# A change to a kernel

A Trainium2 kernel in Tile. Each change is traced through the code before it is run; then its result is given, and at the end why.

## The inputs

From the reference program:

~~~python
D_MODEL = 2048
BATCH = 1
SEQ = 256
DEPTH = 1
CHUNK = 64
Q_BLOCK = 128
ATT_HEADS = 4
ATT_HEAD_DIM = 128
ATT_V_DIM = 2 * ATT_HEAD_DIM
ATT_WIDTH = ATT_HEADS * ATT_V_DIM
ROPE_THETA = 10000.0
CONV_CH = D_MODEL - ATT_WIDTH
CONV_WIDTH = 31
QK_COLS = ATT_HEADS * 2 * ATT_HEAD_DIM
IN_COLS = 2 * QK_COLS + ATT_WIDTH + 2 * CONV_CH
MIX_WIDTH = ATT_WIDTH + CONV_CH
FFN_HIDDEN = int(math.ceil(8 * D_MODEL / 3 / 256) * 256)
EPS = 1e-6
LN_EPS = 1e-5
kernel_name = "hybrid_diffattn_conformerconv_block"
_drawn_inputs = setup_inputs
def setup_inputs(seed: int = 0) -> dict:
    key = jax.random.key(seed)
    ks = jax.random.split(key, 20)
    f32 = jnp.float32
    L = DEPTH
    d = ATT_HEAD_DIM
    nrm = lambda k, shape, s: jax.random.normal(k, shape, f32) * s
    return {
        "x": jax.random.normal(ks[0], (BATCH, SEQ, D_MODEL), f32),
        "norm1_g": 1.0 + nrm(ks[1], (L, D_MODEL), 0.02),
        "w_in": nrm(ks[2], (L, D_MODEL, IN_COLS), D_MODEL ** -0.5),
        "q_norm_g": 1.0 + nrm(ks[3], (L, d), 0.02),
        "k_norm_g": 1.0 + nrm(ks[4], (L, d), 0.02),
        "lambda_q1": nrm(ks[5], (L, d), 0.1),
        "lambda_k1": nrm(ks[6], (L, d), 0.1),
        "lambda_q2": nrm(ks[7], (L, d), 0.1),
        "lambda_k2": nrm(ks[8], (L, d), 0.1),
        "subln_g": 1.0 + nrm(ks[9], (L, ATT_V_DIM), 0.02),
        "conv_w": nrm(ks[10], (L, CONV_WIDTH, 1, CONV_CH), CONV_WIDTH ** -0.5),
        "conv_b": nrm(ks[11], (L, CONV_CH), 0.02),
        "conv_ln_g": 1.0 + nrm(ks[12], (L, CONV_CH), 0.02),
        "conv_ln_b": nrm(ks[13], (L, CONV_CH), 0.02),
        "w_out": nrm(ks[14], (L, MIX_WIDTH, D_MODEL), MIX_WIDTH ** -0.5),
        "norm2_g": 1.0 + nrm(ks[15], (L, D_MODEL), 0.02),
        "w_gate": nrm(ks[16], (L, D_MODEL, FFN_HIDDEN), D_MODEL ** -0.5),
        "w_up": nrm(ks[17], (L, D_MODEL, FFN_HIDDEN), D_MODEL ** -0.5),
        "w_down": nrm(ks[18], (L, FFN_HIDDEN, D_MODEL), FFN_HIDDEN ** -0.5),
    }
def setup_inputs(seed=0):
    import zlib
    import numpy as np
    out = dict(_drawn_inputs(seed))
    spreads = {}
    factors = {'norm1_g': 2.857,
     'q_norm_g': 5.88,
     'k_norm_g': 5.66,
     'lambda_k2': 3.823,
     'subln_g': 5.333,
     'conv_b': 3.369,
     'conv_ln_g': 6.362,
     'conv_ln_b': 7.004,
     'norm2_g': 4.373}
    for name, (base, spread) in spreads.items():
        noise = np.random.default_rng([zlib.crc32(name.encode()), seed]).standard_normal(out[name].shape)
        drawn = base * np.exp(spread * noise) if base else spread * noise
        out[name] = __import__('jax').numpy.asarray(drawn.astype(out[name].dtype))
    for name, factor in factors.items():
        out[name] = (out[name] * factor).astype(out[name].dtype)
    return out
~~~

## The kernel

This version passes the check below. Lines that stand in the diff are not repeated here, as marked.

~~~python
import math
from collections import deque
from contextlib import ExitStack
import numpy as np
import concourse.bass as bass
import concourse.tile as tile
from concourse import mybir
from concourse.masks import make_identity
from concourse._compat import with_exitstack
F32 = mybir.dt.float32
F32R = mybir.dt.float32r
AF = mybir.ActivationFunctionType
ALU = mybir.AluOpType
AX = mybir.AxisListType
P = 128
D = 2048
S = 256
NM = S // P
CHUNK = 64
H = 4
DH = 128
E = 2 * DH
CC = 1024
NCT = CC // P
W = 31
FF = 5632
KD = D // P
N = 512
EPS = 1e-6
LN_EPS = 1e-5
LAMBDA_INIT = 0.8 - 0.6 * math.exp(0.0)
# ... lines 32 to 40 stand in the diff
    ang = np.arange(S, dtype=np.float32)[:, None] * inv[None, :].astype(np.float32)
    c, s = np.cos(ang), np.sin(ang)
    return np.ascontiguousarray(
        np.stack([np.concatenate([c, c], -1), np.concatenate([-s, s], -1)], 1).astype(np.float32)
    )
@with_exitstack
def tile_block(
    ctx: ExitStack,
    tc: tile.TileContext,
    x, norm1_g, w_in, q_norm_g, k_norm_g, lambda_q1, lambda_k1, lambda_q2, lambda_k2,
    subln_g, conv_w, conv_b, conv_ln_g, conv_ln_b, w_out, norm2_g, w_gate, w_up, w_down,
    rope, out,
):
    nc = tc.nc
    PSUM = bass.MemoryType.PSUM
    act, dve, pool, pe, sp = nc.scalar, nc.vector, nc.gpsimd, nc.tensor, nc.sync
    const = ctx.enter_context(tc.tile_pool(name="const", bufs=1))
    lhs = ctx.enter_context(tc.tile_pool(name="lhs", bufs=KD))
    wp = ctx.enter_context(tc.tile_pool(name="wp", bufs=4))
    small = ctx.enter_context(tc.tile_pool(name="small", bufs=4))
    prestack = ExitStack()
    pre = prestack.enter_context(tc.tile_pool(name="pre", bufs=2))
# ... lines 63 to 71 stand in the diff
    pool.memset(neghalf, -0.5)
    NR = KD + KD + 2 + 3 * NCT
    rows = const.tile([NR, P], F32, tag="rows", name="rows")
    r0 = 0
    at = {}
    for key, src, n in (
        ("g1", norm1_g, KD), ("g2", norm2_g, KD), ("sg", subln_g, 2),
        ("cb", conv_b, NCT), ("lg", conv_ln_g, NCT), ("lb", conv_ln_b, NCT),
    ):
        act.dma_start(out=rows[r0 : r0 + n, :], in_=src.rearrange("o (k p) -> (o k) p", p=P))
        at[key] = r0
        r0 += n
    cols = const.tile([P, NR], F32, tag="cols", name="cols")
    ps = aux_ps.tile([P, N], F32, tag="aux", name="ps_cols")
    pe.transpose(ps[:, :NR], rows, ident[:NR, :NR])
    act.copy(cols, ps[:, :NR])
    def col(key, k):
        return cols[:, at[key] + k : at[key] + k + 1]
    cw = const.tile([P, NCT, W], F32, tag="cw", name="cw")
    gcs = {}
    neg_lam = const.tile([P, 1], F32, tag="neg_lam", name="neg_lam")
    def late_constants():
        cw_rows = [pre.tile([W, N], F32, tag="va", name="cw_rows") for _ in range(CC // N)]
        for i in range(CC // N):
            pool.dma_start(out=cw_rows[i], in_=conv_w.rearrange("o w i c -> (o w i) c")[:, i * N : (i + 1) * N])
        rt = [pre.tile([P, 2, DH], F32, tag="pr", name="rt") for _ in range(NM)]
        gb = pre.tile([P, 2, DH], F32, tag="p1", name="gb")
        lamv = pre.tile([P, 4, DH], F32, tag="vb", name="lamv")
        for m in range(NM):
            pool.dma_start(out=rt[m], in_=rope[m * P : (m + 1) * P])
        for i, g in enumerate((q_norm_g, k_norm_g)):
            pool.dma_start(out=gb[:, i, :], in_=g.partition_broadcast(P).rearrange("p o d -> p (o d)"))
        for i, v in enumerate((lambda_q1, lambda_k1, lambda_q2, lambda_k2)):
            pool.dma_start(out=lamv[:, i, :], in_=v.partition_broadcast(P).rearrange("p o d -> p (o d)"))
        pw = aux_ps.tile([P, N], F32, tag="aux", name="ps_cw")
        for ct in range(NCT):
            pe.transpose(pw[:, ct * W : (ct + 1) * W], cw_rows[ct * P // N][:, ct * P % N : ct * P % N + P], ident[:W, :W])
        act.copy(cw.rearrange("p c w -> p (c w)"), pw[:, : NCT * W])
        pool.tensor_scalar(cols[:, at["sg"] : at["sg"] + 2], cols[:, at["sg"] : at["sg"] + 2],
                           1.0 - LAMBDA_INIT, 0.0, ALU.mult, ALU.add)
        pool.tensor_scalar(gb[:, 0, :], gb[:, 0, :], 1.0 / math.sqrt(DH), 0.0, ALU.mult, ALU.add)
        for i, key in enumerate("qk"):
            for m in range(NM):
                t = const.tile([P, 2, DH], F32, tag=f"gcs{key}{m}", name=f"gcs{key}{m}")
                pool.tensor_tensor(t[:, 0, :], rt[m][:, 0, :], gb[:, i, :], ALU.mult)
                hd = DH // 2
                pool.tensor_tensor(t[:, 1, :hd], rt[m][:, 1, :hd], gb[:, i, hd:], ALU.mult)
                pool.tensor_tensor(t[:, 1, hd:], rt[m][:, 1, hd:], gb[:, i, :hd], ALU.mult)
                gcs[key, m] = t
        lp = pre.tile([P, 2, DH], F32, tag="wt", name="lp")
        for i in range(2):
            pool.tensor_tensor(lp[:, i, :], lamv[:, 2 * i, :], lamv[:, 2 * i + 1, :], ALU.mult)
        ls = const.tile([P, 2], F32, tag="ls", name="ls")
        dve.tensor_reduce(ls, lp, AX.X, ALU.add)
        le = const.tile([P, 2], F32, tag="le", name="le")
        act.activation(le, ls, AF.Exp)
        pool.tensor_tensor(neg_lam, le[:, 1:2], le[:, 0:1], ALU.subtract)
        pool.tensor_scalar(neg_lam, neg_lam, 1.0, -LAMBDA_INIT, ALU.mult, ALU.add)
    def rsqrt_mean(dst, ss, n, eps):
        k = dst.shape[-1]
        t = small.tile([P, 8], F32, tag="rsq", name="rsq")
        pool.tensor_scalar(t[:, :k], ss, 1.0 / n, eps, ALU.mult, ALU.add)
        pool.tensor_tensor(dst, t[:, :k], neghalf[:, :k], ALU.pow)
    def lhs_pair(pfx, k):
        hi = lhs.tile([P, S], F32R, tag="lhi", name=f"{pfx}hi{k}")
        lo = lhs.tile([P, S], F32R, tag="llo", name=f"{pfx}lo{k}")
        return hi, lo
    def split_scaled(pair, src, scale):
# ... lines 140 to 172 stand in the diff
        ks = list(ks)
        bkey = bkey if bkey is not None else ("b", len(chunks))
        for i in range(0, len(ks), NK):
            part = ks[i : i + NK]
# ... lines 177 to 260 stand in the diff
        if k == 0:
            dve.tensor_scalar(y[:, ct, :], src, wk, col("cb", ct), ALU.mult, ALU.add)
# ... lines 263 to 285 stand in the diff
            r = small.tile([P, 1], F32, tag="lnr", name="lnr")
            rsqrt_mean(r, mv[:, 1:2], 1.0, LN_EPS)
# ... lines 288 to 304 stand in the diff
                    lo = pre.tile([P, S], F32R, tag="mclo", name=f"mclo{ct}", bufs=NCT)
# ... lines 306 to 321 stand in the diff
                square_sum(ps[m][:, j * DH : (j + 1) * DH], ss[:, j : j + 1], scale=rstd1[m])
# ... lines 323 to 331 stand in the diff
            hd = DH // 2
            bc = lambda ap, n: ap.unsqueeze(1).to_broadcast([P, G, n])
            dve.tensor_tensor(t1, qn, bc(tab[:, 0, :], DH), ALU.mult)
# ... lines 335 to 348 stand in the diff
            for c in range(2):
# ... lines 350 to 355 stand in the diff
            pr = pre.tile([P, 2, S], F32, tag="pr", name="pr")
            sm = small.tile([P, 2], F32, tag="sm", name="sm")
# ... lines 358 to 372 stand in the diff
        pe.transpose(pt[:, 2, :], wts[1][:, P:], ident)
# ... lines 374 to 395 stand in the diff
                pe.transpose(pt[:, e, m * P : (m + 1) * P], atts[m][:, e * P : (e + 1) * P], ident)
        for e in range(2):
# ... lines 398 to 407 stand in the diff
    def out_done(n, ps):
# ... lines 409 to 414 stand in the diff
            for m in range(NM):
# ... lines 416 to 442 stand in the diff
                for m in range(NM):
                    c = (2 * t + i) * P
                    pe.transpose(pt[:, i, m * P : (m + 1) * P], aa[m][:, c : c + P], ident)
            hi = fp.tile([P, 2, S], F32R, tag="ahi", name="ahi", bufs=FGROUPS[0] * 2)
            lo = fp.tile([P, 2, S], F32R, tag="alo", name="alo", bufs=FGROUPS[0] * 2)
            act.copy(hi, pt)
# ... lines 449 to 483 stand in the diff
            block(w_gate, j * N, range(KD), fh, silu_done)
            block(w_up, j * N, range(KD), fh, lambda ps, j=j: up_done(j, ps))
# ... lines 486 to 498 stand in the diff
    "lambda_k2", "subln_g", "conv_w", "conv_b", "conv_ln_g", "conv_ln_b", "w_out", "norm2_g",
    "w_gate", "w_up", "w_down",
]
_FLAT = {"x": (S, D), "w_in": (D, 5120), "w_out": (D, D), "w_gate": (D, FF), "w_up": (D, FF), "w_down": (FF, D)}
def kernel(**inputs):
    import concourse.bacc as _bacc
    from concourse.bass_utils import run_bass_kernel_spmd as _run
    nc = _bacc.Bacc("TRN2", target_bir_lowering=False, num_devices=1)
    arrays, args = {}, []
    given = {name: np.asarray(inputs[name]) for name in _INS}
    given["rope"] = rope_constants()
    for name, a in given.items():
        a = np.ascontiguousarray(a.reshape(_FLAT.get(name, a.shape)))
# ... lines 512 to 518 stand in the diff
~~~

## The check

Each version is built for the chip and then run in the instruction-level simulator with its race detector on. The run must end, and the outputs must be finite and agree with the reference within bounds. A version can fail by a data race, a semaphore race, a deadlock, NaN or inf, wrong values, a read of memory that it has not written, or a refusal by the build. The simulator fills memory that was never written with NaN and refuses most reads of bytes that still belong to an earlier tile. Tile gives a tile its slot at its first write; tiles of one tag take their slots in the order in which the code first writes them, while other ready work may be reordered; a deadlock over slots is found when the kernel is built.

## Change 1, to the kernel above

~~~diff
--- before.py
+++ after.py
@@ -32,9 +32,13 @@
 THETA = 10000.0
 MASKED = -3.0e38
 NK = 2
+DEBUG = 1
 AHEAD = 3
-KTILE_US = 1.28
-TAP_US = 0.337
+RAW_BUFS = 5
+HL_BUFS = 4
+KTILE_US = 1.29
+TAP_US = 0.396
+LO_US = 0.568
 FGROUPS = (6, 5)
 def rope_constants():
     inv = np.float32(THETA) ** (-np.arange(0, DH, 2, dtype=np.float32) / np.float32(DH))
@@ -63,9 +67,6 @@
     acc_ps = ctx.enter_context(tc.tile_pool(name="acc", bufs=4, space=PSUM))
     aux_ps = ctx.enter_context(tc.tile_pool(name="aux", bufs=4, space=PSUM))
     h = [const.tile([P, D], F32, tag=f"h{m}", name=f"h{m}") for m in range(NM)]
-    def load_x(c):
-        for m in range(NM):
-            sp.dma_start(out=h[m][:, c * N : (c + 1) * N], in_=x[m * P : (m + 1) * P, c * N : (c + 1) * N])
     ident = const.tile([P, P], F32, tag="ident", name="ident")
     make_identity(nc, ident)
     neghalf = const.tile([P, 8], F32, tag="neghalf", name="neghalf")
@@ -140,33 +141,23 @@
         hi, lo = pair
         act.activation(hi, src, AF.Copy, scale=scale)
         dve.scalar_tensor_tensor(lo, src, scale, hi.bitcast(F32), ALU.mult, ALU.subtract)
+    running = []
+    def start(gen):
+        running.append(gen)
+    def resume():
+        for g in list(running):
+            if next(g, StopIteration) is StopIteration:
+                running.remove(g)
     side = deque()
     credit = [0.0]
     def spend(us):
         credit[0] -= us
     def run_side():
-        credit[0] = min(credit[0] + NK * KTILE_US, NK * KTILE_US)
+        credit[0] = min(credit[0] + KTILE_US, KTILE_US)
         while side and credit[0] > 0:
             us, fn = side.popleft()
             spend(us)
             fn()
-    def drain_side():
-        print('left', len(side))
-        while side:
-            side.popleft()[1]()
-    def split_chunk(w, k0, nk, c0):
-        raw = wp.tile([P, NK, N], F32, tag="raw", name="raw", bufs=5)
-        parts = [(c0, N)] if isinstance(c0, int) else c0
-        o = 0
-        for c, n in parts:
-            sp.dma_start(out=raw[:, :nk, o : o + n],
-                         in_=w[k0 * P : (k0 + nk) * P, c : c + n].rearrange("(k p) n -> p k n", p=P))
-            o += n
-        hi = wp.tile([P, NK, N], F32R, tag="whi", name="whi")
-        lo = wp.tile([P, NK, N], F32R, tag="wlo", name="wlo")
-        act.copy(hi[:, :nk, :], raw[:, :nk, :])
-        dve.tensor_tensor(lo[:, :nk, :], raw[:, :nk, :], hi[:, :nk, :].bitcast(F32), ALU.subtract)
-        return hi, lo
     chunks = []
     before = {}
     def block(w, c0, ks, xs, done=None, bkey=None, first=True, last=True):
@@ -177,84 +168,118 @@
             end = i + NK >= len(ks)
             chunks.append(dict(w=w, k0=part[0], nk=len(part), c0=c0, xs=xs, bkey=bkey,
                                first=first and i == 0, last=last and end, done=done if end else None))
+    def split_chunk(w, k0, nk, c0, **_):
+        raw = wp.tile([P, NK, N], F32, tag="raw", name="raw", bufs=RAW_BUFS)
+        parts = [(c0, N)] if isinstance(c0, int) else c0
+        o = 0
+        for c, n in parts:
+            sp.dma_start(out=raw[:, :nk, o : o + n],
+                         in_=w[k0 * P : (k0 + nk) * P, c : c + n].rearrange("(k p) n -> p k n", p=P))
+            o += n
+        hi = wp.tile([P, NK, N], F32R, tag="whi", name="whi", bufs=HL_BUFS)
+        lo = wp.tile([P, NK, N], F32R, tag="wlo", name="wlo", bufs=HL_BUFS)
+        act.copy(hi[:, :nk, :], raw[:, :nk, :])
+        dve.tensor_tensor(lo[:, :nk, :], raw[:, :nk, :], hi[:, :nk, :].bitcast(F32), ALU.subtract)
+        spend(LO_US * nk)
+        return hi, lo
+    def operand(xs, k):
+        while (pair := xs(k)) is None:
+            if DEBUG: print("late", k, len(side))
+            while side:
+                side.popleft()[1]()
+            resume()
+        return pair
     accs = {}
+    def multiply(c, hi, lo):
+        key = c["bkey"]
+        if c["first"]:
+            accs[key] = [acc_ps.tile([P, N], F32, tag="acc", name="acc") for _ in range(NM)]
+        ps = accs[key]
+        for j in range(c["nk"]):
+            xhi, xlo = operand(c["xs"], c["k0"] + j)
+            st = c["first"] and j == 0
+            en = c["last"] and j == c["nk"] - 1
+            for m in range(NM):
+                ms = slice(m * P, (m + 1) * P)
+                pe.matmul(ps[m], xhi[:, ms], hi[:, j, :], start=st, stop=False)
+                pe.matmul(ps[m], xhi[:, ms], lo[:, j, :], start=False, stop=False)
+                pe.matmul(ps[m], xlo[:, ms], hi[:, j, :], start=False, stop=en)
+            resume()
+            run_side()
+        if c["done"]:
+            start(c["done"](ps))
     def run_chunks():
         ready = deque()
         n = len(chunks)
-        for i in range(n + AHEAD):
-            if i in before:
-                before[i]()
-            if i < n:
-                c = chunks[i]
-                ready.append(split_chunk(c["w"], c["k0"], c["nk"], c["c0"]))
-            if i < AHEAD:
-                continue
-            c = chunks[i - AHEAD]
-            hi, lo = ready.popleft()
-            key = c["bkey"]
-            if c["first"]:
-                accs[key] = [acc_ps.tile([P, N], F32, tag="acc", name="acc") for _ in range(NM)]
-            ps = accs[key]
-            for j in range(c["nk"]):
-                xhi, xlo = c["xs"](c["k0"] + j)
-                for m in range(NM):
-                    ms = slice(m * P, (m + 1) * P)
-                    st = c["first"] and j == 0
-                    en = c["last"] and j == c["nk"] - 1
-                    pe.matmul(ps[m], xhi[:, ms], hi[:, j, :], start=st, stop=False)
-                    pe.matmul(ps[m], xhi[:, ms], lo[:, j, :], start=False, stop=False)
-                    pe.matmul(ps[m], xlo[:, ms], hi[:, j, :], start=False, stop=en)
-            if c["done"]:
-                c["done"](ps)
-            spend(NK * 0.6)
-            run_side()
+        i = 0
+        for t in range(n):
+            while i < min(n, t + 1 + lead(t)):
+                if i in before:
+                    before[i]()
+                ready.append(split_chunk(**chunks[i]))
+                i += 1
+            multiply(chunks[t], *ready.popleft())
+        while running:
+            resume()
     xT = {}
     rstd1 = [const.tile([P, 1], F32, tag=f"rstd1_{m}", name=f"rstd1_{m}") for m in range(NM)]
-    ss1 = [small.tile([P, D // N], F32, tag=f"ss1_{m}", name=f"ss1_{m}", bufs=1) for m in range(NM)]
+    ss1 = [small.tile([P, KD // NK], F32, tag=f"ss1_{m}", name=f"ss1_{m}", bufs=1) for m in range(NM)]
     def square_sum(src, accum, **kw):
         junk = pre.tile([P, N], F32, tag="junk", name="junk", bufs=1)
         act.activation(junk[:, : src.shape[-1]], src, AF.Square, accum_out=accum, **kw)
+    def x_load(c):
+        cs = slice(c * NK * P, (c + 1) * NK * P)
+        for m in range(NM):
+            sp.dma_start(out=h[m][:, cs], in_=x[m * P : (m + 1) * P, cs])
     def x_chunk(c):
-        load_x(c)
-        for k in range(c * N // P, (c + 1) * N // P):
+        for k in range(c * NK, (c + 1) * NK):
             ps = aux_ps.tile([P, N], F32, tag="aux", name="ps_x")
             for m in range(NM):
                 pe.transpose(ps[:, m * P : (m + 1) * P], h[m][:, k * P : (k + 1) * P], ident)
             xT[k] = lhs_pair("x", k)
             split_scaled(xT[k], ps[:, :S], col("g1", k))
-        for m in range(NM):
-            square_sum(h[m][:, c * N : (c + 1) * N], ss1[m][:, c : c + 1])
-    def x_norm():
+    def x_squares():
+        for c in range(KD // NK):
+            for m in range(NM):
+                square_sum(h[m][:, c * NK * P : (c + 1) * NK * P], ss1[m][:, c : c + 1])
+            if c % 2:
+                yield
         for m in range(NM):
             ss = small.tile([P, 1], F32, tag="ss1", name="ss1")
             dve.tensor_reduce(ss, ss1[m], AX.X, ALU.add)
             rsqrt_mean(rstd1[m], ss, D, EPS)
     NB = N // P
+    HN = N // 2
     upad = [pre.tile([P, NB, S + W - 1], F32, tag=f"upad{b}", name=f"upad{b}", bufs=1) for b in range(CC // N)]
     for b in range(CC // N):
         pool.memset(upad[b][:, :, : W - 1], 0.0)
     y = pre.tile([P, NCT, S], F32, tag="y", name="y", bufs=1)
-    HN = N // 2
     def glu_done(b, ps):
+        yield
+        sig = []
+        for m in range(NM):
+            sig.append(pre.tile([P, HN], F32, tag="sig", name="sig"))
+            act.activation(sig[m], ps[m][:, :HN], AF.Sigmoid, scale=rstd1[m])
+        yield
         us = []
         for m in range(NM):
-            sig = pre.tile([P, HN], F32, tag="sig", name="sig")
-            act.activation(sig, ps[m][:, :HN], AF.Sigmoid, scale=rstd1[m])
             u = pre.tile([P, HN], F32, tag="u", name="u")
-            dve.scalar_tensor_tensor(u, ps[m][:, HN:], rstd1[m], sig, ALU.mult, ALU.mult)
+            dve.scalar_tensor_tensor(u, ps[m][:, HN:], rstd1[m], sig[m], ALU.mult, ALU.mult)
             us.append(u)
+        spend(0.7)
+        yield
         pt = aux_ps.tile([P, 2, S], F32, tag="aux", name="ps_u")
         for j in range(2):
             for m in range(NM):
                 pe.transpose(pt[:, j, m * P : (m + 1) * P], us[m][:, j * P : (j + 1) * P], ident)
         c0 = 2 * b
         act.copy(upad[c0 // NB][:, c0 % NB : c0 % NB + 2, W - 1 :], pt)
-        spend(0.7)
+        yield
         for k in range(W):
             for ct in (c0, c0 + 1):
                 side.append((TAP_US, lambda k=k, ct=ct: tap(k, ct)))
         if b % 2:
-            side.append((1.2, lambda: conv_back(b // 2)))
+            side.append((0.0, lambda: start(conv_back(b // 2))))
     def tap(k, ct):
         src = upad[ct // NB][:, ct % NB, k : k + S]
         wk = cw[:, ct, k : k + 1]
@@ -263,23 +288,27 @@
         else:
             dve.scalar_tensor_tensor(y[:, ct, :], src, wk, y[:, ct, :], ALU.mult, ALU.add)
     ytok = {}
-    stats = {}
-    def conv_back(b):
-        for m in range(NM):
-            pt = aux_ps.tile([P, N], F32, tag="aux", name="ps_y")
-            for i in range(N // P):
-                pe.transpose(pt[:, i * P : (i + 1) * P], y[:, b * (N // P) + i, m * P : (m + 1) * P], ident)
-            if m not in stats:
-                stats[m] = pre.tile([P, 2, dve.BN_STATS_DIM], F32, tag=f"stats{m}", name=f"stats{m}", bufs=1)
-            dve.bn_stats(stats[m][:, b, :], pt)
-            yt = upad[b].rearrange("p c s -> p (c s)")[:, m * N : (m + 1) * N]
-            act.copy(yt, pt)
-            ytok[m, b] = yt
-        if b == 1:
-            layer_norm()
+    stats = [small.tile([P, 2, dve.BN_STATS_DIM], F32, tag=f"stats{m}", name=f"stats{m}", bufs=1) for m in range(NM)]
     mixc = {}
     mixa = {}
-    def layer_norm():
+    def conv_back(b):
+        pts = []
+        for m in range(NM):
+            pt = aux_ps.tile([P, N], F32, tag="aux", name="ps_y")
+            for i in range(NB):
+                pe.transpose(pt[:, i * P : (i + 1) * P], y[:, b * NB + i, m * P : (m + 1) * P], ident)
+            pts.append(pt)
+        yield
+        for m in range(NM):
+            dve.bn_stats(stats[m][:, b, :], pts[m])
+            yt = upad[b].rearrange("p c s -> p (c s)")[:, m * N : (m + 1) * N]
+            act.copy(yt, pts[m])
+            ytok[m, b] = yt
+        spend(1.2)
+        if b == 0:
+            return
+        yield
+        lnr, lnb = [], []
         for m in range(NM):
             mv = small.tile([P, 2], F32, tag="mv", name="mv")
             dve.bn_aggr(mv, stats[m].rearrange("p a b -> p (a b)"))
@@ -288,17 +317,23 @@
             nmr = small.tile([P, 1], F32, tag="lnb", name="lnb")
             pool.tensor_tensor(nmr, mv[:, 0:1], r, ALU.mult)
             pool.tensor_scalar(nmr, nmr, -1.0, 0.0, ALU.mult, ALU.add)
-            for b in range(2):
-                act.activation(ytok[m, b], ytok[m, b], AF.Identity, bias=nmr, scale=r)
+            lnr.append(r)
+            lnb.append(nmr)
+        yield
+        yield
         for b in range(2):
-            for t in range(N // P // 2):
+            for m in range(NM):
+                act.activation(ytok[m, b], ytok[m, b], AF.Identity, bias=lnb[m], scale=lnr[m])
+            yield
+        for b in range(2):
+            for t in range(NB // 2):
                 pt = aux_ps.tile([P, 2, S], F32, tag="aux", name="ps_ln")
                 for j in range(2):
                     i = 2 * t + j
                     for m in range(NM):
                         pe.transpose(pt[:, j, m * P : (m + 1) * P], ytok[m, b][:, i * P : (i + 1) * P], ident)
                 for j in range(2):
-                    ct = b * (N // P) + 2 * t + j
+                    ct = b * NB + 2 * t + j
                     z = pre.tile([P, S], F32, tag="z", name="z")
                     act.activation(z, pt[:, j, :], AF.Silu, bias=col("lb", ct), scale=col("lg", ct))
                     hi = pre.tile([P, S], F32R, tag="mchi", name=f"mchi{ct}", bufs=NCT)
@@ -306,16 +341,14 @@
                     act.copy(hi, z)
                     dve.tensor_tensor(lo, z, hi.bitcast(F32), ALU.subtract)
                     mixc[ct] = (hi, lo)
+                spend(0.7)
+                yield
     v_sb = [pre.tile([P, H * E], F32, tag=f"v{m}", name=f"v{m}", bufs=1) for m in range(NM)]
     qkT = {key: pre.tile([P, 2 * H, S], F32, tag=f"{key}T", name=f"{key}T", bufs=1) for key in "qk"}
-    def v_done(b, ps):
-        for m in range(NM):
-            act.activation(v_sb[m][:, b * N : (b + 1) * N], ps[m], AF.Copy, scale=rstd1[m])
-        attend_values(2 * b)
-        attend_values(2 * b + 1)
     def qk_done(key, b, ps):
-        spend(4.2)
         G = N // DH
+        yield
+        fs = []
         for m in range(NM):
             ss = small.tile([P, G], F32, tag="ssq", name="ssq")
             for j in range(G):
@@ -323,9 +356,14 @@
             f = small.tile([P, G], F32, tag="fq", name="fq")
             rsqrt_mean(f, ss, DH, EPS)
             pool.tensor_scalar(f, f, rstd1[m], 0.0, ALU.mult, ALU.add)
+            fs.append(f)
+            yield
+        yield
+        for m in range(NM):
             qn = pre.tile([P, G, DH], F32, tag="va", name="qn")
             for j in range(G):
-                act.activation(qn[:, j, :], ps[m][:, j * DH : (j + 1) * DH], AF.Copy, scale=f[:, j : j + 1])
+                act.activation(qn[:, j, :], ps[m][:, j * DH : (j + 1) * DH], AF.Copy, scale=fs[m][:, j : j + 1])
+            yield
             t1 = pre.tile([P, G, DH], F32, tag="vb", name="t1")
             t2 = pre.tile([P, G, DH], F32, tag="vc", name="t2")
             tab = gcs[key, m]
@@ -335,14 +373,21 @@
             dve.tensor_tensor(t2[:, :, :hd], qn[:, :, hd:], bc(tab[:, 1, :hd], hd), ALU.mult)
             dve.tensor_tensor(t2[:, :, hd:], qn[:, :, :hd], bc(tab[:, 1, hd:], hd), ALU.mult)
             dve.tensor_tensor(t1, t1, t2, ALU.add)
+            spend(2.1)
+            yield
             pt = aux_ps.tile([P, G, P], F32, tag="aux", name="ps_qk")
             for j in range(G):
                 pe.transpose(pt[:, j, :], t1[:, j, :], ident)
             act.copy(qkT[key][:, b * G : (b + 1) * G, m * P : (m + 1) * P], pt)
+        if key == "q":
+            yield
+            for hd in (2 * b, 2 * b + 1):
+                start(attend_scores(hd))
+                yield
+                yield
     wTs = {}
     def attend_scores(hd):
-        spend(2.6)
-        wts = []
+        scs = []
         for m in range(NM):
             L = (m + 1) * P
             sc = aux_ps.tile([P, 2, S], F32, tag="aux", name="ps_s")
@@ -350,6 +395,12 @@
                 g = 2 * hd + c
                 pe.matmul(sc[:, c, :L], qkT["q"][:, g, m * P : (m + 1) * P], qkT["k"][:, g, :L],
                           start=True, stop=True)
+            scs.append(sc)
+        yield
+        prs, sms = [], []
+        for m in range(NM):
+            L = (m + 1) * P
+            sc = scs[m]
             dve.memset(sc[:CHUNK, :, L - CHUNK : L], MASKED)
             nmx = small.tile([P, 2], F32, tag="nmx", name="nmx")
             dve.tensor_reduce(nmx, sc[:, :, :L], AX.X, ALU.max, negate=True)
@@ -358,15 +409,36 @@
             for c in range(2):
                 act.activation(pr[:, c, :L], sc[:, c, :L], AF.Exp, bias=nmx[:, c : c + 1],
                                accum_out=sm[:, c : c + 1])
+            prs.append(pr)
+            sms.append(sm)
+        spend(1.4)
+        yield
+        yield
+        rs, a1s = [], []
+        for m in range(NM):
             r = small.tile([P, 2], F32, tag="r", name="r")
-            dve.reciprocal(r, sm)
+            dve.reciprocal(r, sms[m])
             a1 = small.tile([P, 1], F32, tag="a1", name="a1")
             pool.tensor_tensor(a1, r[:, 1:2], neg_lam, ALU.mult)
+            rs.append(r)
+            a1s.append(a1)
+        spend(0.3)
+        yield
+        p1s = []
+        for m in range(NM):
+            L = (m + 1) * P
             p1 = pre.tile([P, S], F32, tag="p1", name="p1")
-            act.activation(p1[:, :L], pr[:, 1, :L], AF.Copy, scale=a1)
+            act.activation(p1[:, :L], prs[m][:, 1, :L], AF.Copy, scale=a1s[m])
+            p1s.append(p1)
+        yield
+        wts = []
+        for m in range(NM):
+            L = (m + 1) * P
             wt = pre.tile([P, S], F32, tag="wt", name="wt")
-            dve.scalar_tensor_tensor(wt[:, :L], pr[:, 0, :L], r[:, 0:1], p1[:, :L], ALU.mult, ALU.add)
+            dve.scalar_tensor_tensor(wt[:, :L], prs[m][:, 0, :L], rs[m][:, 0:1], p1s[m][:, :L], ALU.mult, ALU.add)
             wts.append(wt)
+        spend(0.7)
+        yield
         pt = aux_ps.tile([P, 3, P], F32, tag="aux", name="ps_wt")
         pe.transpose(pt[:, 0, :], wts[0][:, :P], ident)
         pe.transpose(pt[:, 1, :], wts[1][:, :P], ident)
@@ -374,22 +446,39 @@
         wT = pre.tile([P, 3, P], F32, tag="wT", name="wT")
         act.copy(wT, pt)
         wTs[hd] = wT
+    def v_done(b, ps):
+        yield
+        for m in range(NM):
+            act.activation(v_sb[m][:, b * N : (b + 1) * N], ps[m], AF.Copy, scale=rstd1[m])
+        yield
+        for hd in (2 * b, 2 * b + 1):
+            start(attend_values(hd))
+            yield
     def attend_values(hd):
-        spend(0.7)
+        while hd not in wTs:
+            yield
         wT = wTs.pop(hd)
-        atts = []
+        os_, rs, atts = [], [], []
         for m in range(NM):
             o = aux_ps.tile([P, N], F32, tag="aux", name="ps_o")
             for k in range(m + 1):
                 pe.matmul(o[:, :E], wT[:, (0 if m == 0 else 1 + k), :], v_sb[k][:, hd * E : (hd + 1) * E],
                           start=k == 0, stop=k == m)
+            os_.append(o)
+        yield
+        for m in range(NM):
             ss = small.tile([P, 1], F32, tag="sso", name="sso")
-            square_sum(o[:, :E], ss)
+            square_sum(os_[m][:, :E], ss)
             r = small.tile([P, 1], F32, tag="ro", name="ro")
             rsqrt_mean(r, ss, E, EPS)
+            rs.append(r)
+        yield
+        yield
+        for m in range(NM):
             at_ = pre.tile([P, E], F32, tag="att", name="att")
-            act.activation(at_, o[:, :E], AF.Copy, scale=r)
+            act.activation(at_, os_[m][:, :E], AF.Copy, scale=rs[m])
             atts.append(at_)
+        yield
         pt = aux_ps.tile([P, 2, S], F32, tag="aux", name="ps_at")
         for e in range(2):
             for m in range(NM):
@@ -398,10 +487,7 @@
             mixa[2 * hd + e] = lhs_pair("a", 2 * hd + e) if hd >= 2 else tuple(
                 pre.tile([P, S], F32R, tag=t, name=t, bufs=4) for t in ("mahi", "malo"))
             split_scaled(mixa[2 * hd + e], pt[:, e, :], col("sg", e))
-    def q_done(b, ps):
-        qk_done("q", b, ps)
-        attend_scores(2 * b)
-        attend_scores(2 * b + 1)
+        spend(0.7)
     hT = {}
     ss2 = [const.tile([P, 4], F32, tag=f"ss2_{m}", name=f"ss2_{m}") for m in range(NM)]
     rstd2 = [const.tile([P, 1], F32, tag=f"rstd2_{m}", name=f"rstd2_{m}") for m in range(NM)]
@@ -409,6 +495,7 @@
         cs = slice(n * N, (n + 1) * N)
         for m in range(NM):
             dve.tensor_tensor(h[m][:, cs], h[m][:, cs], ps[m], ALU.add)
+        yield
         for t in range(N // P):
             k = n * (N // P) + t
             pt = aux_ps.tile([P, N], F32, tag="aux", name="ps_h")
@@ -416,27 +503,37 @@
                 pe.transpose(pt[:, m * P : (m + 1) * P], h[m][:, k * P : (k + 1) * P], ident)
             hT[k] = lhs_pair("h", k)
             split_scaled(hT[k], pt[:, :S], col("g2", k))
+            if t % 2:
+                yield
         for m in range(NM):
             square_sum(h[m][:, cs], ss2[m][:, n : n + 1])
         if n == D // N - 1:
+            yield
             for m in range(NM):
                 ss = small.tile([P, 1], F32, tag="ssh", name="ssh")
                 dve.tensor_reduce(ss, ss2[m], AX.X, ALU.add)
                 rsqrt_mean(rstd2[m], ss, D, EPS)
+            yield
+            yield
+            prestack.close()
+            ffn["pool"] = ctx.enter_context(tc.tile_pool(name="ffn", bufs=1))
     ffn = {}
     actT = {}
     sil = {}
     def silu_done(ps):
+        yield
         for m in range(NM):
             sil[m] = ffn["pool"].tile([P, N], F32, tag="sil", name="sil", bufs=4)
             act.activation(sil[m], ps[m], AF.Silu, scale=rstd2[m])
     def up_done(j, ps):
         fp = ffn["pool"]
+        yield
         aa = []
         for m in range(NM):
             a = fp.tile([P, N], F32, tag="a", name="a", bufs=4)
             dve.scalar_tensor_tensor(a, ps[m], rstd2[m], sil[m], ALU.mult, ALU.mult)
             aa.append(a)
+        yield
         for t in range(N // P // 2):
             pt = aux_ps.tile([P, 2, S], F32, tag="aux", name="ps_a")
             for i in range(2):
@@ -449,35 +546,29 @@
             dve.tensor_tensor(lo, pt, hi.bitcast(F32), ALU.subtract)
             for i in range(2):
                 actT[j * (N // P) + 2 * t + i] = (hi[:, i, :], lo[:, i, :])
+            yield
     def down_done(g, n, ps):
         cs = slice(n * N, (n + 1) * N)
         for m in range(NM):
             dve.tensor_tensor(h[m][:, cs], h[m][:, cs], ps[m], ALU.add)
             if g == len(FGROUPS) - 1:
                 sp.dma_start(out=out[m * P : (m + 1) * P, cs], in_=h[m][:, cs])
+        yield
     QC, KC, VC, AC, GC = 0, 1024, 2048, 3072, 4096
-    fx = lambda k: xT[k]
-    fm = lambda k: mixa[k] if k < 8 else mixc[k - 8]
-    fh = lambda k: hT[k]
-    fa = lambda k: actT[k]
+    fx, fh, fa = xT.get, hT.get, actT.get
+    fm = lambda k: mixa.get(k) if k < 8 else mixc.get(k - 8)
     for b in range(CC // HN):
         block(w_in, [(GC + b * HN, HN), (AC + b * HN, HN)], range(KD), fx, lambda ps, b=b: glu_done(b, ps))
     for b in range(2):
         block(w_in, KC + b * N, range(KD), fx, lambda ps, b=b: qk_done("k", b, ps))
-        block(w_in, QC + b * N, range(KD), fx, lambda ps, b=b: q_done(b, ps))
+        block(w_in, QC + b * N, range(KD), fx, lambda ps, b=b: qk_done("q", b, ps))
         block(w_in, VC + b * N, range(KD), fx, lambda ps, b=b: v_done(b, ps))
     for ks, first, last in ((range(0, 4), True, False), (range(4, 8), False, False), (range(8, 16), False, True)):
         for n in range(2):
             block(w_out, n * N, ks, fm, (lambda ps, n=n: out_done(n, ps)) if last else None,
                   bkey=("o", n), first=first, last=last)
-        if not last:
-            n_conv = len(chunks)
     for n in range(2, 4):
         block(w_out, n * N, range(16), fm, lambda ps, n=n: out_done(n, ps))
-    def to_ffn():
-        prestack.close()
-        ffn["pool"] = ctx.enter_context(tc.tile_pool(name="ffn", bufs=1))
-    n_ffn = len(chunks)
     j0 = 0
     for g, nb in enumerate(FGROUPS):
         for j in range(j0, j0 + nb):
@@ -486,13 +577,18 @@
         for n in range(D // N):
             block(w_down, n * N, range(j0 * 4, (j0 + nb) * 4), fa, lambda ps, g=g, n=n: down_done(g, n, ps))
         j0 += nb
-    per = N // P // NK
-    for c in range(D // N):
-        before[c * per] = lambda c=c: x_chunk(c)
-    before[D // N * per - 1] = x_norm
-    before[D // N * per] = late_constants
-    before[n_ffn + AHEAD] = to_ffn
-    before[n_conv + AHEAD] = drain_side
+    XC = KD // NK
+    lead = lambda t: 1 if t < XC else AHEAD
+    def x_first(c):
+        if c == 0:
+            x_load(0)
+        if c + 1 < XC:
+            x_load(c + 1)
+        x_chunk(c)
+    for c in range(XC):
+        before[c] = lambda c=c: x_first(c)
+    before[2] = lambda: (x_first(2), start(x_squares()))
+    before[XC] = late_constants
     run_chunks()
 _INS = [
     "x", "norm1_g", "w_in", "q_norm_g", "k_norm_g", "lambda_q1", "lambda_k1", "lambda_q2",
@@ -512,7 +608,7 @@
         arrays[f"in_{name}_dram"] = a
         args.append(nc.dram_tensor(f"in_{name}_dram", a.shape, mybir.dt.from_np(a.dtype), kind="ExternalInput").ap())
     args.append(nc.dram_tensor("out_0_dram", (S, D), F32, kind="ExternalOutput").ap())
-    with tile.TileContext(nc, schedule_with_timeline_sim=True) as tc:
+    with tile.TileContext(nc) as tc, tc.manual_schedule():
         tile_block(tc, *args)
     r = _run(nc, [arrays], core_ids=[0])
     return np.asarray(r.results[0]["out_0_dram"]).reshape(1, S, D)
~~~

### Trace

1. Hunks in the diff's order.
   - Constants: `RAW_BUFS = 5`, `HL_BUFS = 4`, `LO_US`, new costs. `load_x` is removed.
   - `running`, `start` and `resume` make the done callbacks into generators. `run_side` runs per k tile. `drain_side` is removed.
   - `split_chunk` moves: tags raw, whi, wlo. `operand`, `multiply` and `run_chunks` use `lead(t)` and touch acc PSUM.
   - `x_load`, `x_chunk`, `x_squares`: tiles `h`, `ss1` (now 8 columns), tag junk.
   - `glu_done`, `conv_back`: tags sig, u, aux, stats, z, mchi, mclo.
   - `qk_done`, `attend_scores`, `v_done`, `attend_values`: tags va, vb, vc, pr, sm, r, a1, p1, wt, wT, att, aux.
   - `out_done`, `silu_done`, `up_done`, `down_done`: yields; the pool swap moves into `out_done`.
   - `fm` uses `.get`; `before` is rebuilt with `x_first`; the context becomes `tc.manual_schedule()`.

2. Weight slots. For t >= 8 the loop splits up to chunk t+3 before `multiply(chunks[t])`. Chunks t to t+3 fill `HL_BUFS = 4`, and t+3 reuses the slot of t-1, whose matmuls are already emitted. Raw has 5 slots and is freed by the copy and the subtract of its own chunk. This closes.

3. Accumulators: acc has 4 slots, two blocks of two. `qk_done` last reads `ps` at its 7th resume, and the block after next begins 16 resumes later. The first two `w_out` blocks need v1's slots at k tile 5, and `v_done` reads `ps` at its second resume. `out_done` reads at its first. This closes.

4. The `lhs` tags have 16 slots. mixa 4 to 7 take four x slots after the last x matmul. hT 0 to 11 take the other twelve, and hT 12 to 15 come in `out_done` of n = 3, after every matmul on mixa. This closes.

5. Is every column of `h` loaded before `x_squares` reads it? At t=0 the loop runs i=0,1, so `x_load` covers 0,1,2. At t=1, `before[2]` loads chunk 3 and starts `x_squares`. Its first resume (t=1, j=0) squares chunks 0,1, and the second squares 2,3. At t=2, `x_first(3)` loads chunk 4. The resume after j=0 then continues to c=4 and c=5, since `if c % 2: yield` stops only on odd c. `x_load(5)` stands in `x_first(4)`, called at t=3. So `square_sum(h[m][:, 1280:1536], ...)` is emitted before the DMA that writes those bytes. Nothing else writes them earlier: `h` is a const tile of its own. This is a read of unwritten memory, holding NaN in the simulator.

6. Aux slots (4). The two `attend_values` of a pair hold two `os_` each. A writes at resume 4 and reads last at 7, while B writes at 5. All four slots are full after resume 5. Could `conv_back(0)` arrive there? Side credit gains 1.29 per k tile and pays 1.136 per chunk. Taps begin at block 1, k tile 5. By block 5, k tile 16, the supply is 2.58 + 37 * 1.444 = 56.01, less 2.1 for three glu and 4.2 for k0, giving 49.71 against 124 * 0.396 = 49.10. It starts there and allocates at block 6, tile 1, clear of that window. `conv_back(1)` is forced by `operand` at mixc 0, long after the last value head. The aux count closes.

7. `pre` slots in the attention. The pool is `pre = ... tile_pool(name="pre", bufs=2)`, and `pr = pre.tile([P, 2, S], F32, tag="pr", name="pr")` gives no `bufs`, so two slots. One head now takes both: m=0 and m=1 are put in `prs` before either is consumed. In the old code each m finished with its `pr` before the next m began.

8. Count resumes of `attend_scores` for head 2b:
   - first: sc;
   - second: Exp into pr;
   - third: empty;
   - fourth: r and a1;
   - fifth: p1, `act.activation(p1[:, :L], prs[m][:, 1, :L], ...)`;
   - sixth: wt, the last read of pr.

   `qk_done` for q runs `start(attend_scores(hd))`, then two yields, then starts the next head. With the first head's sc at resume 11, the second is started at 12, writes sc at 13 and reaches its Exp at 14. At 14 the first head is only at r and a1; its p1 comes at 15 and wt at 16.

9. Does something free a `pr` slot before that? Both slots hold head 2b's tiles until p1 (ACT) and wt (DVE). The second head's Exp is an ACT instruction that first writes a third `pr`, so it must have a slot. It stands in the ACT order ahead of the p1 copies whose completion is part of the release. The PSUM page of the Trainium skill states that the ScalarE queue is strict FIFO, so a later ACT instruction cannot pass the waiting one. Exp waits on the release, the release waits on p1, and p1 stands behind Exp: a cycle.

10. Could a reorder break the cycle? The old context had `schedule_with_timeline_sim=True`, under which ready p1 work could move forward. The new one is `tc.manual_schedule()`, and the hand-placed yields rely on the written order. Taken at its name, it emits in code order and leaves no room for p1 to precede Exp. How that mode treats a slot not yet released is not printed, which is the remaining doubt.

11. Other tags in the same stretch: sm, r and nmx have 4 slots and two heads take 4. p1 of the second head comes at 17, after wt of the first at 16. wt of the second comes at 18, after the transposes at 17. These close.

12. Weighing. Two faults stand: the early square of `h` chunk 5, met only when the program is simulated, and the `pr` cycle from step 9, met while slots are assigned during the build. The build comes first, so the forecast is a deadlock over the `pr` slots; if the builder moved p1 forward, the unwritten read of step 5 would be next.

Verdict before the run: it deadlocks (chance of passing: 3 in 100).

### Result

The version deadlocked.

~~~text
DeadlockException: Deadlock detected!
Tile pr_1758 (needed by I-1760, InstActivation from kernel.py::410) is waiting for a slot of tag 'pr' (without tag= or offset=, a tile's tag is its name) of pool 'pre' (bufs=2); all of that tag's slots are held by pr_1712, pr_1719.
Tile raw_1969 (needed by I-1970, InstDMACopy from kernel.py::176) is waiting for a slot of tag 'raw' (without tag= or offset=, a tile's tag is its name) of pool 'wp' (bufs=5); all of that tag's slots are held by raw_1769, raw_1803, raw_1841, raw_1874, raw_1928.
If the tiles on a line above must be live at the same time, raise bufs= for their tag or give some of them another tag.
  line 611, in kernel: with tile.TileContext(nc) as tc, tc.manual_schedule():
~~~

## Trying a fix

Steps 7 to 9: `pr_1712` and `pr_1719` are the first head's two tiles, `pr_1758` the second head's first Exp output, and `raw_1969` waits behind that stall. Four yields between the starts supply the missing distance. The early read of step 5 is mended too.

~~~diff
--- before.py
+++ after.py
@@ -386,4 +386,6 @@
                 yield
                 yield
+                yield
+                yield
     wTs = {}
     def attend_scores(hd):
@@ -588,5 +590,5 @@
     for c in range(XC):
         before[c] = lambda c=c: x_first(c)
-    before[2] = lambda: (x_first(2), start(x_squares()))
+    before[5] = lambda: (x_first(5), start(x_squares()))
     before[XC] = late_constants
     run_chunks()
~~~

The second Exp moves to resume 16, behind the first head's `wt`. Its `wT` comes at 21, just before the second `attend_values` takes it, so aux peaks at four. Squares start at t=4; chunk 7 is loaded at t=5 before its square, and `rstd1` precedes the first sigmoid. No tile grows. Left is a hidden fault elsewhere in the rewritten order, a modest risk. Chance of passing: 82 in 100.

The patched version passed the check.

The run confirms that the patched version builds and passes; it was not run on a chip. The patch cures the deadlock, giving up two resumes of overlap between a pair's heads. More `pr` slots, also for `rt`, which shares the tag, would be another place if space allowed. Moving `x_squares` to `before[5]` was not tested alone, so the run does not prove that hunk necessary.

## Why change 1 failed

A tile that needs a slot waits for the last use of the tile that holds it, so where each engine keeps code order, that use must not stand behind the waiting write on its engine, nor depend on work that does. The rule comes from the message, with its held slots, and from the code order that the build kept on ACT. Before the change, each m emitted its p1 and `wt` reads before the next m allocated a `pr`, which protected these lines.

On a chip. The build stops while the instructions are being ordered, so no program exists and nothing reaches a chip.

The trace in hindsight. The forecast was right, and steps 7 to 9 decided it. The doubt of step 10, how `tc.manual_schedule()` treats a slot not yet released, is settled for this case: the build did not move the p1 copies ahead of the waiting Exp.

The early read of step 5 holds in the code, but no run showed it: the failing version stopped in the build, before any simulation. In the patched version `x_squares` starts at t=4, and each chunk's load is emitted before its square.

To carry over. When a manually ordered kernel interleaves work that ran piece after piece, as with generators, count for each tag how many tiles the overlapping pieces hold between first write and last use, and compare that with `bufs`. Where the count is larger, see whether a last use stands behind the waiting write on its engine, or depends on work that does.
